# A change to a kernel

A Trainium2 kernel in raw Bass. Each change is traced through the code before it is run; then its result is given, and at the end why.

## The inputs

From the reference program:

~~~python
D_MODEL = 1024
BATCH = 1
SEQ = 512
DEPTH = 2
CHUNK = 64
Q_BLOCK = 128
DSA_Q_BLOCK = 64
ROPE_THETA = 10000.0
HEAD_DIM = 64
LN_EPS = 1e-5
DIFF_HEADS = 4
DIFF_V_DIM = 2 * HEAD_DIM
DSA_HEADS = 8
IDX_HEADS = 4
DSA_TOPK_MAX = 256
IDX_W_SCALE = (IDX_HEADS * HEAD_DIM) ** -0.5
FOX_HEADS = 8
N_BRANCH = 3
BRANCH_WIDTH = 512
N_EXPERTS = 32
N_GROUPS = 4
EXPERTS_PER_GROUP = N_EXPERTS // N_GROUPS
TOP_K = 2
D_EXPERT = 512
MOE_BLOCK = 128
DEEPNORM_ALPHA = (2 * DEPTH) ** 0.25
DEEPNORM_BETA = (8 * DEPTH) ** -0.25
DIFF_QK_WIDTH = DIFF_HEADS * 2 * HEAD_DIM
DIFF_V_WIDTH = DIFF_HEADS * DIFF_V_DIM
DSA_WIDTH = DSA_HEADS * HEAD_DIM
IDX_Q_WIDTH = IDX_HEADS * HEAD_DIM
FOX_WIDTH = FOX_HEADS * HEAD_DIM
IN_SPLITS = (DIFF_QK_WIDTH, DIFF_QK_WIDTH, DIFF_V_WIDTH,
             DSA_WIDTH, DSA_WIDTH, DSA_WIDTH,
             IDX_Q_WIDTH, HEAD_DIM, IDX_HEADS,
             FOX_WIDTH, FOX_WIDTH, FOX_WIDTH, FOX_HEADS,
             N_BRANCH * D_MODEL)
def setup_inputs(seed: int = 0) -> dict:
    key = jax.random.key(seed)
    ks = jax.random.split(key, 20)
    def nrm(k, shape, scale):
        return jax.random.normal(k, shape, jnp.float32) * scale
    x = nrm(ks[0], (BATCH, SEQ, D_MODEL), 1.0)
    offset = jax.random.randint(ks[1], (BATCH, 1), 0, SEQ, dtype=jnp.int32)
    positions = offset + jnp.arange(SEQ, dtype=jnp.int32)[None, :]
    return {
        'x': x,
        'positions': positions,
        'ln_in_g': 1.0 + nrm(ks[2], (D_MODEL,), 0.02),
        'ln_in_b': nrm(ks[3], (D_MODEL,), 0.02),
        'w_in': nrm(ks[4], (DEPTH, D_MODEL, IN_WIDTH), D_MODEL ** -0.5),
        'b_forget': 3.0 + nrm(ks[5], (DEPTH, FOX_HEADS), 0.5),
        'diff_lam': nrm(ks[6], (DEPTH, 4, HEAD_DIM), 0.1),
        'diff_norm_g': 1.0 + nrm(ks[7], (DEPTH, DIFF_V_DIM), 0.02),
        'w_br': nrm(ks[8], (DEPTH, N_BRANCH, BRANCH_WIDTH, D_MODEL),
                    BRANCH_WIDTH ** -0.5 * DEEPNORM_BETA),
        'w_o': nrm(ks[9], (DEPTH, D_MODEL, D_MODEL), D_MODEL ** -0.5 * DEEPNORM_BETA),
        'ln1_g': 1.0 + nrm(ks[10], (DEPTH, D_MODEL), 0.02),
        'ln1_b': nrm(ks[11], (DEPTH, D_MODEL), 0.02),
        'w_router': nrm(ks[12], (D_MODEL, N_EXPERTS), D_MODEL ** -0.5),
        'b_router': nrm(ks[13], (N_EXPERTS,), 0.01),
        'w_gate': nrm(ks[14], (DEPTH, N_EXPERTS, D_MODEL, D_EXPERT), D_MODEL ** -0.5),
        'w_up': nrm(ks[15], (DEPTH, N_EXPERTS, D_MODEL, D_EXPERT), D_MODEL ** -0.5),
        'w_down': nrm(ks[16], (DEPTH, N_EXPERTS, D_EXPERT, D_MODEL),
                      D_EXPERT ** -0.5 * DEEPNORM_BETA),
        'ln2_g': 1.0 + nrm(ks[17], (DEPTH, D_MODEL), 0.02),
        'ln2_b': nrm(ks[18], (DEPTH, D_MODEL), 0.02),
    }
def setup_inputs(seed=0):
    import zlib
    import numpy as np
    out = dict(_drawn_inputs(seed))
    spreads = {}
    factors = {'diff_norm_g': 3.552}
    for name, (base, spread) in spreads.items():
        noise = np.random.default_rng([zlib.crc32(name.encode()), seed]).standard_normal(out[name].shape)
        drawn = base * np.exp(spread * noise) if base else spread * noise
        out[name] = __import__('jax').numpy.asarray(drawn.astype(out[name].dtype))
    for name, factor in factors.items():
        out[name] = (out[name] * factor).astype(out[name].dtype)
    return out
~~~

## The kernel

This version passes the check below. Parts that the changes do not touch are left out, as marked.

~~~python
import math
from contextlib import ExitStack
import numpy as np
import concourse.bass as bass
from concourse import mybir
ALU = mybir.AluOpType
ACT = mybir.ActivationFunctionType
AX = mybir.AxisListType
F32 = mybir.dt.float32
BF16 = mybir.dt.bfloat16
I32 = mybir.dt.int32
F32R = mybir.dt.float32r
U32 = mybir.dt.uint32
P = 128
T = 512
NT = T // P
D = 1024
KD = D // P
DEPTH = 2
# ... lines 20 to 40 left out
PAIRS = 4
NSTEP = PAIRS * NT
Q_ORDER = (0, 3, 1, 2)
CAP = 64
NOV = (2 * T - 1) // CAP
OVQ = (T - 1) // CAP
NBLK = NEXP + NOV
# ... lines 48 to 53 stand in the diff
UNIT = PIECE // 4
# ... lines 55 to 59 left out
    def __init__(self, book, name, sem, turns=NTURN):
        self.book, self.sem, self.turns = book, sem, turns
# ... lines 62 to 64 left out
        book.live[name] = self.n
    def tick(self, key=None, by=1):
        s = self.book.scope
        self.n[s] += by
        if key is not None:
            self.marks[key] = (s, self.n[s])
        return by
# ... lines 72 to 85 left out
    def at(self, key, l=0, i=NTURN - 1):
        s, n = self.marks.get(key, ("pre", 0))
        return self.value(s, n, l, i)
# ... lines 89 to 94 left out
        self.totals, self.marks, self.live, self.where, self.scope = {}, {}, {}, {}, "pre"
# ... lines 96 to 99 left out
class Bank:
    def __init__(self, book, b, tensor, full, read):
        self.t = tensor
        self.full = Signal(book, f"bank{b}", full)
        self.read = read
def trunk(nc, book, ins, out):
# ... lines 106 to 109 left out
    h_rows = nc.dram_tensor("h_rows", [T, D], F32).ap()
    y_halves = nc.dram_tensor("y_halves", [2 * T * 2, D // 2], F32).ap()
    with ExitStack() as ctx:
        def sb(name, shape, dt=F32):
            return ctx.enter_context(nc.sbuf_tensor(name, shape, dt))
        def signal(name, turns=NTURN):
            return Signal(book, name, ctx.enter_context(nc.semaphore(name)), turns)
# ... lines 117 to 122 stand in the diff
        hT_hi, hT_lo = sb("hT_hi", [P, KD, T], F32R), sb("hT_lo", [P, KD, T], F32R)
        w_hi, w_lo = sb("w_hi", [P, 2, UNIT], F32R), sb("w_lo", [P, 2, UNIT], F32R)
        ring = sb("ring", [P, RING, PIECE])
# ... lines 126 to 140 left out
        br = sb("br", [P, NEXP])
# ... lines 142 to 150 left out
        scr = sb("scr", [P, 18176])
        qT = scr[:, 0:2048].rearrange("p (b t) -> p b t", t=T)
        kT = scr[:, 2048:4096].rearrange("p (b t) -> p b t", t=T)
        v = scr[:, 4096:6144].rearrange("p (b t) -> p b t", t=T)
        yT = scr[:, 6144:10240].rearrange("p (b t) -> p b t", t=T)
        iqT = scr[:, 6144:7168].rearrange("p (b t) -> p b t", t=T)
        ikT = scr[:, 7168:7680]
        oT = scr[:, 10240:12288].rearrange("p (b t) -> p b t", t=T)
        pbuf = scr[:, 12288:14336].rearrange("p (n j k) -> p n j k", n=2, j=2)
# ... lines 160 to 166 stand in the diff
        relu = [scr[:, 14336:14848], scr[:, 14848:15360]]
        ffx, ffe = scr[0:8, 15360:15872], scr[0:8, 15872:16384]
        lamv = scr[:, 7680:7936].rearrange("p (a d) -> p a d", d=HD)
        score3 = sb("score3", [P, T])
# ... lines 171 to 199 left out
        both = scr[:, RT + 816:RT + 880].bitcast(BF16).rearrange("p (t e) -> p t e", e=NEXP)
# ... lines 201 to 230 left out
        idle = ctx.enter_context(nc.semaphore("idle"))
# ... lines 232 to 260 left out
        p_ready = signal("p_ready")
# ... lines 262 to 267 stand in the diff
        rows_written = signal("rows_written")
# ... lines 269 to 289 left out
        pieces = ["idx"]
# ... lines 291 to 297 stand in the diff
            return slots[slot].rearrange("p (k c) -> p k c", k=k0)
        IDX_W, IWT, FFT = 424, 32, 64
        idx_cols = ring[:, in_slot["idx"], 0:KD * IDX_W].rearrange("p (k c) -> p k c", c=IDX_W)
        units = [(name, q) for name in pieces if name[1:] != "br" and name[:2] != "wo" for q in range(4)]
        unit_no = {unit: n for n, unit in enumerate(units)}
        def raw_unit(name, q):
            w = cols(in_slot[name])
# ... lines 305 to 320 left out
        def wait_unit_used(eng, name, q, l):
# ... lines 322 to 324 left out
            else:
                b = book.where.get(key, 0)
                eng.wait_ge(bank[b].full.sem, bank[b].full.at(key, l))
        last_reader = {"wo0": ("m", NT - 1, 1), "wo1": ("m", NT - 1, 1)}
# ... lines 329 to 335 stand in the diff
            return Q_ORDER[n % NT]
        def tok(t):
            return slice(t * P, (t + 1) * P)
        with nc.Block() as block:
            def over_load(sp, one, j, b):
                sp.wait_ge(over_y.sem, over_y.value("over", 0, 0, b))
                alone(sp)
                e = sp.value_load(sched[0:1, bass.ds(j + 1, 1)], min_val=0, max_val=NEXP - 1)
                for s, w in enumerate((w_gate, w_up, w_down)):
                    src = w[one, bass.ds(e, 1)].rearrange("o q p c -> p (o q c)")
                    sp.dma_start(ring[:, s, :], src).then_inc(over_w.sem, over_w.tick(by=16))
                sp.wait_ge(over_y.sem, over_y.value("over", 1, 0, b))
                alone(sp)
            def alone(eng):
                eng.sem_inc(idle, 1)
# ... lines 351 to 354 left out
            def overflow(eng, l, body):
# ... lines 356 to 358 left out
                before = eng.snap(blocks_before[eng.engine], min_val=0, max_val=NOV * DEPTH)
# ... lines 360 to 367 left out
            def _(sp):
                book.scope = "pre"
                sp.dma_start(r1.bitcast(I32), positions[0].partition_broadcast(P)).then_inc(
                    pos_land.sem, pos_land.tick("all", 16))
                sp.dma_start(cf[:, :], c_f32).then_inc(pos_land.sem, pos_land.tick("all", 16))
                sp.dma_start(h[:, :, :], x[0].rearrange("(t p) d -> p t d", p=P)).then_inc(
                    x_land.sem, x_land.tick("all", 16))
                for src, dst in ((c_bf16, cb[:, :]),
# ... lines 376 to 379 left out
                    sp.dma_start(dst, src).then_inc(const_land.sem, const_land.tick("all", 16))
                count_blocks(sp)
                with sp.Fori(0, DEPTH) as l:
                    book.scope = "layer"
                    one = bass.ds(l, 1)
                    def multiplied(key, i=NTURN - 1):
                        b = book.where.get(key, 0)
                        sp.wait_ge(bank[b].full.sem, bank[b].full.at(key, l, i))
                        alone(sp)
                    def released(name):
                        if name in last_reader:
                            multiplied(last_reader[name])
                        else:
                            sp.wait_ge(lo_ready.sem, lo_ready.at((name, 3), l))
# ... lines 394 to 400 stand in the diff
                                    (b_forget[one, :].rearrange("o c -> c o"), b_f[FFT:FFT + 8, :]),
                                    (diff_lam[one].rearrange("o a d -> (o a d)").partition_broadcast(P),
                                     lamv[:, :, :].rearrange("p a d -> p (a d)")),
# ... lines 404 to 411 stand in the diff
                                     (w_in[one, :, COL["ik"]:COL["iw"] + 32].rearrange("o (k p) c -> p (o k) c", p=P),
# ... lines 413 to 415 left out
                        elif name[1:] == "br":
                            parts = [(w_br[one, WBR[name[0]]].rearrange("o (k p) c -> p (o k) c", p=P), cols(s, KB))]
                        elif name[:2] == "wo":
# ... lines 419 to 423 left out
                        for src, dst in parts:
                            sp.dma_start(dst, src).then_inc(land[s].sem, land[s].tick(name, 16))
                    def expert_piece(n, key, e):
                        s, m = expert_slot(n // 3, n % 3), n % 3
                        src = (w_gate, w_up, w_down)[m][one, e].rearrange("o q p c -> p (o q c)")
                        sp.dma_start(slots[s], src).then_inc(land[s].sem, land[s].tick(key, 16))
# ... lines 430 to 437 stand in the diff
                    with sp.Fori(0, NTURN - 1) as i:
                        book.scope = "pair"
                        for n in range(3 * EPT):
                            used(n, i)
                            after = n + XRING
                            expert_piece(after % (3 * EPT), None, bass.ds(i * EPT + after // 3, 1))
                    book.scope = "tail"
                    for n in range(3 * EPT - XRING):
                        used(n)
                        after = n + XRING
# ... lines 448 to 451 left out
                    sp.wait_ge(got_used.sem, got_used.at(0, l))
                    alone(sp)
            @block.tensor
            def _(pe):
                mm = nc.tensor.matmul
                turn = {"pj": 0}
                def free(b, l=0, i=0):
                    pe.wait_ge(bank[b].read, bank[b].full.now(l, i))
                def filled(ins, b, key):
                    book.where[key] = b
                    ins.then_inc(bank[b].full.sem, bank[b].full.tick(key))
                def in_sbuf(b, key, l=0, i=NTURN - 1):
                    pe.wait_ge(bank[b].read, bank[b].full.at(key, l, i))
# ... lines 465 to 477 left out
                def split_product(out, a, b, first, last):
                    mm(out, a[0], b[1], start=first, stop=False)
                    mm(out, a[1], b[0], start=False, stop=False)
                    return mm(out, a[0], b[0], start=False, stop=last)
                def unit(name, q, l):
                    pe.wait_ge(lo_ready.sem, lo_ready.at((name, q), l))
                    parts = [unit_part(part, name, q) for part in (w_hi, w_lo)]
                    return lambda k, c=slice(None): [part[:, k, c] for part in parts]
                def hT(k, c=slice(None)):
                    return hT_hi[:, k, c], hT_lo[:, k, c]
                def project(key, l, name, q, b=None):
                    if b is None:
                        b = turn["pj"] % 4
                        turn["pj"] += 1
                    w = unit(name, q, l)
                    free(b, l)
                    for k in range(KD):
                        ins = split_product(bank[b].t, w(k), hT(k), k == 0, k == KD - 1)
                    filled(ins, b, key)
# ... lines 497 to 529 left out
                def queries_keys_values(br, l):
# ... lines 531 to 534 left out
                    first = turn["pj"]
                    turn["pj"] += NT
                    for q in range(4):
                        w = unit(name, q, l)
                        for t in range(NT):
                            b = (first + t) % 4
                            if q == 0:
                                free(b, l)
                            for k in range(2):
                                ins = split_product(bank[b].t, hT(2 * q + k, tok(t)), w(k), q + k == 0, q + k == 4)
                            if q == 3:
                                filled(ins, b, (name, t))
                        if q < 3:
                            ins.then_inc(unit_used.sem, unit_used.tick((name, q)))
# ... lines 549 to 557 stand in the diff
                        pe.wait_ge(keep_ready.sem, keep_ready.at("keep", l))
                    for t in range(NT):
                        in_sbuf(book.where[(br + "v", t)], (br + "v", t), l)
                    def scores(n):
                        p, t = n // NT, tile_of(n)
                        W = width(t)
                        part = br != "s" or t == 0
                        for j in range(2):
                            free(2 * (n % 2) + j, l)
# ... lines 567 to 570 left out
                        for j in range(2):
                            b = 2 * (n % 2) + j
                            o = bank[b].t
                            if br == "f":
                                mm(o[:, 0:W], pick[:, 2 * p + j:2 * p + j + 1].to_broadcast([CROWS, P]), c_parts[:, 0:W], start=False, stop=True)
                            if not part:
                                ins = mm(o[:, 0:W], identb, keep[:, (t - 1) * T:(t - 1) * T + W], start=False,
                                         stop=True)
                            else:
                                ins = mm(o[:, t * P:W], identb, causal_mask if br == "f" else chunk_mask,
                                         start=False, stop=True, skip_group_check=True)
                            filled(ins, b, ("score", br, n, j))
                    def turn_probs(n):
                        t = tile_of(n)
                        pe.wait_ge(p_ready.sem, p_ready.at((br, n), l))
                        for j in range(1 if br == "d" else 2):
                            b = 4 + (n % 2 if br == "d" else j)
                            free(b, l)
                            for k in range(t + 1):
# ... lines 590 to 598 stand in the diff
                            for k in range(t + 1):
                                ins = mm(bank[b].t[:, 0:P], ptb[:, n % 2, k * P:(k + 1) * P], v[:, k, tok(p)],
                                         start=(k == 0), stop=(k == t))
                        else:
                            for j in range(2):
                                in_sbuf(4 + j, ("pt", br, n, j), l)
                                for k in range(t + 1):
                                    ins = mm(bank[b].t[j * HD:(j + 1) * HD, 0:P],
                                             v[:, k, (2 * p + j) * HD:(2 * p + j + 1) * HD],
                                             ptb[:, n % 2, j * 512 + k * P:j * 512 + (k + 1) * P],
# ... lines 609 to 620 stand in the diff
                            values(n - 3)
                        if br == "d" and n >= 4:
# ... lines 623 to 640 stand in the diff
                    landed("wo1", l)
                    for t in range(NT):
                        for half in range(2):
                            b = 4 + (2 * t + half) % 4
                            free(b, l)
                            for k in range(KD):
                                w = cols(in_slot["wo0" if k < KB else "wo1"], KB)
                                ins = mm(bank[b].t, yT[:, k, tok(t)], w[:, k % KB, half * 512:(half + 1) * 512],
                                         start=(k == 0), stop=(k == KD - 1))
# ... lines 650 to 717 left out
                def expert_turn(l, i):
                    def piece_landed(e, m):
                        s, n = expert_slot(e, m), 3 * e + m
                        pe.wait_ge(land[s].sem, land[s].at(("first", n % XRING), l) + i * land[s].total["pair"]
# ... lines 722 to 751 left out
                book.scope = "pre"
# ... lines 753 to 759 stand in the diff
                count_blocks(pe)
                with pe.Fori(0, DEPTH) as l:
                    book.scope = "layer"
                    for b in range(4):
                        pe.wait_ge(bank[b].read, bank[b].full.now(l))
# ... lines 765 to 777 left out
                    for b in range(8):
                        pe.wait_ge(bank[b].read, bank[b].full.now(l))
# ... lines 780 to 782 left out
            def _(act):
                rope_n = [0]
                split = [0]
                def filled(b, key, l=0, i=NTURN - 1):
                    act.wait_ge(bank[b].full.sem, bank[b].full.at(key, l, i))
                def in_sbuf(b, key, l=0, i=NTURN - 1):
                    act.wait_ge(bank[b].read, bank[b].full.at(key, l, i))
                def copy(dst, b, src, scale=1.0):
                    nc.scalar.activation(dst, src, ACT.Copy, scale=scale).then_inc(bank[b].read, 1)
# ... lines 792 to 799 left out
                def split_to(last, l):
                    while split[0] <= unit_no[last]:
                        name, q = units[split[0]]
                        s = in_slot[name]
                        act.wait_ge(land[s].sem, land[s].at(name, l))
                        if split[0] >= 2:
                            wait_unit_used(act, *units[split[0] - 2], l)
                        nc.scalar.activation(unit_part(w_hi, name, q), raw_unit(name, q), ACT.Copy).then_inc(
                            hi_ready.sem, hi_ready.tick((name, q)))
                        split[0] += 1
                def take_z(key, l, scale=1.0, after=None):
                    r = rope_n[0]
                    rope_n[0] += 1
                    b = book.where.get(key, 0)
# ... lines 814 to 816 left out
                    copy(z[r % 2], b, bank[b].t, scale)
                    in_sbuf(b, key, l)
# ... lines 819 to 822 left out
                def take_projections(br, l):
# ... lines 824 to 830 stand in the diff
                            split_to(units[unit_no[key] + 1], l)
                            sc = SCALE if what == "q" else 1.0
                            if br == "f":
                                b = book.where.get(key, 0)
                                filled(b, key, l)
                                copy((qT if what == "q" else kT)[:, n, :], b, bank[b].t, sc)
                            else:
                                take_z(key, l, sc)
                    split_to((br + "v", 3), l)
                    for t in range(NT):
                        b = book.where.get((br + "v", t), 0)
                        filled(b, (br + "v", t), l)
# ... lines 843 to 848 stand in the diff
                            act.wait_ge(max_ready.sem, max_ready.at((br, n), l))
                            if n >= 2:
                                for j in range(1 if br == "d" else 2):
                                    filled(4 + (n % 2 if br == "d" else j), ("pt", br, n - 2, j), l)
                            for j in range(2):
                                b = 2 * (n % 2) + j
# ... lines 855 to 870 stand in the diff
                                                     accum_out=ssq[m % 2]).then_inc(ssq_ready.sem, ssq_ready.tick(m))
                            else:
# ... lines 873 to 891 stand in the diff
                nc.scalar.activation(cos, z[1], ACT.Sin).then_inc(act_seq.sem, act_seq.tick("trig"))
                take_hT("ln0")
                act.wait_ge(const_land.sem, const_land.at("all"))
                nc.scalar.activation(wr_hi[:, 0:KD * NEXP], wr, ACT.Copy).then_inc(wr_hi_ready.sem, wr_hi_ready.tick("wr"))
                count_blocks(act)
                with act.Fori(0, DEPTH) as l:
# ... lines 898 to 907 left out
                    for t in range(1, NT):
                        for hd in range(IDX_H):
# ... lines 910 to 912 left out
                            nc.scalar.activation(relu[m % 2][:, 0:width(t)], bank[hd].t[:, 0:width(t)],
                                                 ACT.Relu).then_inc(bank[hd].read, 1)
# ... lines 915 to 927 left out
                    nc.scalar.activation(affT, bank[4].t[0:NEXP, :], ACT.Sigmoid).then_inc(
# ... lines 929 to 959 left out
            def _(dve):
# ... lines 961 to 965 left out
                def filled(b, key, l=0, i=NTURN - 1):
                    dve.wait_ge(bank[b].full.sem, bank[b].full.at(key, l, i))
                def in_sbuf(b, key, l=0, i=NTURN - 1):
                    dve.wait_ge(bank[b].read, bank[b].full.at(key, l, i))
                def split_to(last, l):
                    while split[0] <= unit_no[last]:
                        name, q = units[split[0]]
                        dve.wait_ge(hi_ready.sem, hi_ready.at((name, q), l))
                        V.tensor_tensor(unit_part(w_lo, name, q), raw_unit(name, q),
                                        unit_part(w_hi, name, q).bitcast(F32), ALU.subtract).then_inc(
                            lo_ready.sem, lo_ready.tick((name, q)))
                        split[0] += 1
                def take_hT(key, t, l):
                    for half in range(2):
                        b = 2 * (t % 2) + half
                        dst = slice(4 * half, 4 * half + 4), tok(t)
                        dve.wait_ge(hT_hi_ready.sem, hT_hi_ready.at((key, t, half), l))
                        V.tensor_tensor(hT_lo[:, dst[0], dst[1]], bank[b].t.rearrange("p (k c) -> p k c", c=P),
                                        hT_hi[:, dst[0], dst[1]].bitcast(F32), ALU.subtract).then_inc(bank[b].read, 1)
# ... lines 985 to 1010 left out
                def rope(r, key, src_key, dst, l):
# ... lines 1012 to 1016 left out
                    V.tensor_tensor(dst, r1, r2, ALU.add).then_inc(roped.sem, roped.tick(("n", r)))
# ... lines 1018 to 1034 left out
                def forget_sums(l):
# ... lines 1036 to 1043 left out
                    for part in range(3):
# ... lines 1045 to 1048 left out
                        V.tensor_copy(c_parts[32 * part:32 * part + 8, :], c_part).then_inc(
                            cum_ready.sem, cum_ready.tick("cum"))
                        dve.wait_ge(cum_ready.sem, cum_ready.now(l))
                def pick_keys(l, n, last):
                    for m in range(n, last):
                        t, r = 1 + m // (TOPK // 8), m % (TOPK // 8)
                        alone(dve)
                        link(V.max(top8, score[t]), l)
                        alone(dve)
                        link(V.match_replace(score[t], top8, score[t], TAKEN), l)
                        if r == TOPK // 8 - 1:
                            V.tensor_scalar(keep[:, (t - 1) * T:(t - 1) * T + width(t)], score[t], 0.5 * TAKEN, NEG,
                                            ALU.is_gt, ALU.mult).then_inc(keep_ready.sem, keep_ready.tick("keep"))
                def lambdas(l):
                    dve.wait_ge(lam_exp.sem, lam_exp.at("lam", l))
                    link(V.tensor_tensor(lamw[:, 6:7], lamw[:, 5:6], lamw[:, 4:5], ALU.subtract), l)
                    V.tensor_tensor(neg_lam, lamw[:, 6:7], laminit[:, 0:1], ALU.subtract).then_inc(
# ... lines 1066 to 1071 stand in the diff
                        filled(b, ("score", br, n, 0), l)
                        filled(b + 1, ("score", br, n, 1), l)
                        V.tensor_reduce(neg_max[n % 2], ps[:, b:b + 2, 0:W], AX.X, ALU.max, negate=True).then_inc(
                            max_ready.sem, max_ready.tick((br, n)))
                    def normalise(n):
# ... lines 1077 to 1080 left out
                        in_sbuf(b, ("score", br, n, 0), l)
                        in_sbuf(b + 1, ("score", br, n, 1), l)
# ... lines 1083 to 1092 left out
                    def take_probs(n):
# ... lines 1094 to 1103 stand in the diff
                                               ALU.mult).then_inc(bank[b].read, 1)
                    for n in range(NSTEP + 3):
                        if n < NSTEP:
                            row_max(n)
                        if 1 <= n < NSTEP + 1:
                            normalise(n - 1)
                        if br != "d" and 2 <= n < NSTEP + 2:
# ... lines 1111 to 1133 stand in the diff
                            b = 4 + (2 * t + half) % 4
                            filled(b, ("m", t, half), l)
                            hh = h[:, t, half * 512:(half + 1) * 512]
                            V.scalar_tensor_tensor(hh, hh, ALPHA, bank[b].t, ALU.mult, ALU.add).then_inc(
                                bank[b].read, 1)
                            in_sbuf(b, ("m", t, half), l)
                    return source
                def route(l):
# ... lines 1142 to 1146 left out
                    V.tensor_copy(aff, bank[6].t[:, 0:P].rearrange("p (t e) -> p t e", e=NEXP)).then_inc(bank[6].read, 1)
# ... lines 1148 to 1202 left out
                    V.tensor_copy(cum, bank[5].t[:, P:P + NEXP]).then_inc(bank[5].read, 1)
# ... lines 1204 to 1247 left out
                def indices(l):
# ... lines 1249 to 1254 left out
                    V.scalar_tensor_tensor(y_at, at, half_less, empty, ALU.add, ALU.add).then_inc(bank[5].read, 1)
# ... lines 1256 to 1290 left out
                V.tensor_tensor(wr_lo[:, 0:KD * NEXP], wr, wr_hi[:, 0:KD * NEXP].bitcast(F32), ALU.subtract).then_inc(
                    wr_ready.sem, wr_ready.tick("wr"))
                for part in (wr_hi, wr_lo):
                    V.memset(part[:, KD * NEXP:WRW].bitcast(F32), 0.0).then_inc(wr_ready.sem, wr_ready.tick("wr"))
# ... lines 1295 to 1298 left out
                with dve.Fori(0, DEPTH) as l:
# ... lines 1300 to 1310 left out
                    V.tensor_scalar(ffx, bank[b_iw].t[FFT:FFT + 8, :], b_f[FFT:FFT + 8, 0:1], None, ALU.add).then_inc(
                        bank[b_iw].read, 1)
                    filled(6, "iw", l)
                    V.tensor_copy(iw[:, :, :], bank[6].t[:, 0:NT * IDX_H].rearrange("p (t c) -> p t c", c=IDX_H)).then_inc(
                        bank[6].read, 1)
                    in_sbuf(6, "iw", l)
# ... lines 1317 to 1321 left out
                        lam_prod.sem, lam_prod.tick("lam"))
# ... lines 1323 to 1329 stand in the diff
                        if br_ != "f":
                            for what, dst in (("q", qT), ("k", kT)):
                                for n in range(KB):
                                    split_to(units[unit_no[br_ + what, n] + 2], l)
                                    rope(r, (br_ + what, n), (br_ + what, n), dst[:, n, :], l)
                                    r += 1
                            split_to((br_ + "g0", 1), l)
# ... lines 1337 to 1342 left out
                    def rows(e, i=0):
                        n = e % 2
                        filled(n, ("x", e), l, i)
                        V.tensor_copy(xT[n], bank[n].t.rearrange("p (k c) -> p k c", c=C)).then_inc(bank[n].read, 1)
                    rows(0)
                    with dve.Fori(0, NTURN) as i:
                        book.scope = "pair"
                        def hidden(e):
# ... lines 1351 to 1353 left out
                            V.tensor_tensor(hid[n], act_g[n], bank[b].t[C:2 * C, :], ALU.mult).then_inc(bank[b].read, 1)
# ... lines 1355 to 1382 left out
            def _(pool):
# ... lines 1384 to 1406 left out
                def gather_rows(n, sig, key=None):
                    pool.indirect_dma_start(
                        out=xin[n], out_offset=None, in_=h_rows,
                        in_offset=bass.IndirectOffsetOnAxis(ap=x_now[n], axis=0),
                        bounds_check=T - 1, oob_is_err=False).then_inc(sig.sem, sig.tick(key, 16))
                def scatter_rows(n, sig, key=None):
                    pool.indirect_dma_start(
                        out=y_halves, out_offset=bass.IndirectOffsetOnAxis(ap=y_now[n], axis=0),
                        in_=ysb[n], in_offset=None,
                        bounds_check=4 * T - 1, oob_is_err=False).then_inc(sig.sem, sig.tick(key, 16))
# ... lines 1417 to 1426 left out
                with pool.Fori(0, DEPTH) as l:
                    book.scope = "layer"
                    for n in range(NSTEP):
# ... lines 1430 to 1434 left out
                        alone(pool)
# ... lines 1436 to 1442 stand in the diff
                    inverse_roots("ln1", l)
# ... lines 1444 to 1456 left out
                    with pool.Fori(0, NTURN) as i:
# ... lines 1458 to 1464 left out
                        def store(e):
                            n = e % 2
                            pool.wait_ge(bank[6 + n].read, bank[6 + n].full.at(("y", e), l, i))
# ... lines 1468 to 1521 left out
    for part in range(3):
# ... lines 1523 to 1541 left out
    book = Book()
# ... lines 1543 to 1552 left out
~~~

## The check

Each version is built for the chip and then run in the instruction-level simulator with its race detector on. The run must end, and the outputs must be finite and agree with the reference within bounds. A version can fail by a data race, a semaphore race, a deadlock, NaN or inf, wrong values, a read of memory that it has not written, or a refusal by the build. The simulator fills memory that was never written with NaN and refuses most reads of bytes that still belong to an earlier tile. The race detector takes semaphore waits and drains, with what follows from them, as order. Queue order serves between TensorE's matmuls and transposes, except in the row-tile case below; on another engine it does not order a compute instruction's write after an earlier compute instruction's read, whatever the distance. It also counts as data races, when nothing orders them, two engines on one PSUM bank and 32-partition quadrant, reads included; two matmuls from different row tiles of one tiling mode into one bank and quadrant; and two Pool instructions in which different Q7 cores both read or both write the same 16 partitions, the cores being counted from each operand's start partition. A wait on an engine's compute instruction covers its earlier compute instructions. Most reads of SBUF or PSUM bytes last written under another tensor's name are refused, padding included.

## Change 1, to the kernel above

~~~diff
--- before.py
+++ after.py
@@ -48,6 +48,7 @@
 EPT = 4
 NTURN = NEXP // EPT
 RING = 4
+MRING = 3
 XRING = RING + 2
 PIECE = 4096
 CROWS = 72
@@ -117,6 +118,10 @@
         ps = ctx.enter_context(nc.psum_tensor("ps", [P, 8, 512], F32))
         bank = [Bank(book, b, ps[:, b, :], ctx.enter_context(nc.semaphore(f"bank{b}_full")),
                      ctx.enter_context(nc.semaphore(f"bank{b}_read"))) for b in range(8)]
+        OB = 8
+        bank += [Bank(book, OB + n, ps[:, 7, n * 256:(n + 1) * 256],
+                      ctx.enter_context(nc.semaphore(f"bank{OB + n}_full")),
+                      ctx.enter_context(nc.semaphore(f"bank{OB + n}_read"))) for n in range(2)]
         h = sb("h", [P, NT, D])
         with nc.sbuf_tensor("xslot", [P, XRING - RING, PIECE], F32) as xslot:
             pass
@@ -160,7 +165,7 @@
         z = [scr[:, 12288:12800], scr[:, 12800:13312]]
         r1, r2 = scr[:, 13312:13824], scr[:, 13824:14336]
         z_turned = [scr[:, 14336:14848], scr[:, 14848:15360]]
-        gate = [scr[:, 12288:12800], scr[:, 12800:13312]]
+        gate = ring[:, MRING, :].rearrange("p (c t) -> p c t", t=T)
         prod = scr[:, 13312:13824]
         ptb = scr[:, 14336:16384].rearrange("p (n w) -> p n w", n=2)
         wr = scr[:, 14336:14336 + KD * NEXP]
@@ -262,6 +267,7 @@
         ssq_ready = signal("ssq_ready")
         rms_ready = signal("rms_ready")
         y_ready = signal("y_ready")
+        gate_ready = signal("gate_ready")
         aff_ready = signal("aff_ready")
         hot_ready = signal("hot_ready")
         index_ready = signal("index_ready")
@@ -291,7 +297,7 @@
         for b in BRANCHES:
             pieces += [b + "q", b + "k", b + "v", b + "g0", b + "g1", b + "br"]
         pieces += ["wo0", "wo1"]
-        in_slot = {name: n % RING for n, name in enumerate(pieces)}
+        in_slot = {name: n % MRING for n, name in enumerate(pieces)}
         slots = [ring[:, s, :] for s in range(RING)]
         slots += [xslot[:, s, :] for s in range(XRING - RING)]
         def cols(slot, k0=KD):
@@ -329,7 +335,7 @@
         for b in BRANCHES:
             last_reader[b + "br"] = ("br", b, KD - 1)
         def expert_slot(e, m):
-            return (1, 2, 3, 0, 4, 5)[(3 * e + m) % XRING]
+            return (0, MRING, 1, 2, 4, 5)[(3 * e + m) % XRING]
         def width(t):
             return (t + 1) * P
         def tile_of(n):
@@ -394,7 +400,7 @@
                             alone(sp)
                     for n, name in enumerate(pieces):
                         s = in_slot[name]
-                        if n == RING:
+                        if n == MRING:
                             sp.wait_ge(h_ready.sem, h_ready.start(l))
                             alone(sp)
                             for src, dst in (
@@ -404,8 +410,8 @@
                                     (c_lam[one, :].rearrange("o c -> (o c)").partition_broadcast(P), laminit[:, :]),
                                     (diff_norm_g[one, :].rearrange("o c -> (o c)").partition_broadcast(P), norm_g[:, :])):
                                 sp.dma_start(dst, src).then_inc(small_land.sem, small_land.tick("all", 16))
-                        if n >= RING:
-                            released(pieces[n - RING])
+                        if n >= MRING:
+                            released(pieces[n - MRING])
                         if name == "idx":
                             parts = [(w_in[one, :, COL["iq"]:COL["iw"]].rearrange("o (k p) c -> p (o k) c", p=P),
                                       idx_cols[:, :, 0:320]),
@@ -430,8 +436,11 @@
                     def used(n, i=NTURN - 1):
                         multiplied(("y", n // 3) if n % 3 == 2 else ("gu", n // 3), i)
                     for n in range(XRING):
-                        if n < RING:
+                        if expert_slot(n // 3, n % 3) < MRING:
                             released([p_ for p_ in pieces if in_slot[p_] == expert_slot(n // 3, n % 3)][-1])
+                        elif n < RING:
+                            sp.wait_ge(y_ready.sem, y_ready.at("y", l))
+                            alone(sp)
                         else:
                             multiplied("router")
                         expert_piece(n, ("first", n), slice(n // 3, n // 3 + 1))
@@ -549,9 +558,6 @@
                 def attention(br, l):
                     if br == "f":
                         pe.wait_ge(cum_ready.sem, cum_ready.at("cum", l))
-                        for t in range(NT):
-                            for what in "qk":
-                                in_sbuf(book.where[(br + what, t)], (br + what, t), l)
                     else:
                         pe.wait_ge(roped.sem, roped.at((br + "k", KB - 1), l))
                     if br == "s":
@@ -590,9 +596,18 @@
                                 ins = nc.tensor.transpose(bank[b].t[:, k * P:(k + 1) * P],
                                                           pbuf[:, n % 2, j, k * P:(k + 1) * P], ident)
                             filled(ins, b, ("pt", br, n, j))
+                    def gate_half(n):
+                        c, part = divmod(n, 2)
+                        w = unit(br + "g" + str(c // 4), c % 4, l)
+                        if part == 0:
+                            free(6, l)
+                        for k in range(part * KD // 2, (part + 1) * KD // 2):
+                            ins = split_product(bank[6].t, w(k), hT(k), k == 0, k == KD - 1)
+                        if part:
+                            filled(ins, 6, ("g", br, c))
                     def values(n):
                         p, t = n // NT, tile_of(n)
-                        b = 6 + n % 2
+                        b = OB + n % 2
                         free(b, l)
                         if br == "d":
                             in_sbuf(4 + n % 2, ("pt", br, n, 0), l)
@@ -609,12 +624,13 @@
                                              start=(k == 0), stop=(k == t))
                         filled(ins, b, ("o", br, n))
                     def turn_normed(n):
-                        b = 6 + n % 2
+                        b = OB + n % 2
                         free(b, l)
                         filled(nc.tensor.transpose(bank[b].t[:, 0:P], onorm[n % 2], ident), b, ("on", n))
                     for n in range(NSTEP + 4):
                         if n < NSTEP:
                             scores(n)
+                            gate_half(n)
                         if 2 <= n < NSTEP + 2:
                             turn_probs(n - 2)
                         if 3 <= n < NSTEP + 3:
@@ -623,18 +639,16 @@
                             turn_normed(n - 4)
                 def gated_output(br, l):
                     for n in (NSTEP - 2, NSTEP - 1):
-                        b = 6 + n % 2
+                        b = OB + n % 2
                         in_sbuf(b, ("on", n) if br == "d" else ("o", br, n), l)
                     landed(br + "br", l)
                     wb = cols(in_slot[br + "br"], KB)
                     for c in range(KD):
-                        b = c % 2
-                        project(("g", br, c), l, br + "g" + str(c // 4), c % 4, b)
-                        free(2 + b, l)
+                        free(c % 4, l)
                         for k in range(KB):
-                            ins = mm(bank[2 + b].t, wb[:, k, c * P:(c + 1) * P], oT[:, k, :], start=(k == 0),
+                            ins = mm(bank[c % 4].t, wb[:, k, c * P:(c + 1) * P], oT[:, k, :], start=(k == 0),
                                      stop=(k == KB - 1))
-                        filled(ins, 2 + b, ("br", br, c))
+                        filled(ins, c % 4, ("br", br, c))
                 def output(l):
                     pe.wait_ge(y_ready.sem, y_ready.at("y", l))
                     landed("wo0", l)
@@ -753,7 +767,7 @@
                 pe.wait_ge(const_land.sem, const_land.at("all"))
                 transpose_h("ln0")
                 pe.wait_ge(wr_ready.sem, wr_ready.at("wr"))
-                for b in range(4, 8):
+                for b in range(4, OB + 2):
                     pe.sem_inc(bank[b].full.sem, bank[b].full.tick())
                     pe.sem_inc(bank[b].read, 1)
                 pe.sem_inc(over_y.sem, over_y.tick())
@@ -824,7 +838,7 @@
                     if br != "f":
                         for c in (KD - 2, KD - 1):
                             before = BRANCHES[BRANCHES.index(br) - 1]
-                            in_sbuf(2 + c % 2, ("br", before, c), l)
+                            in_sbuf(c % 4, ("br", before, c), l)
                     for what in "qk":
                         for n in range(KB):
                             key = (br + what, n)
@@ -843,6 +857,7 @@
                         copy(v[:, t, :], b, bank[b].t)
                     split_to((br + "g0", 1), l)
                 def attention(br, l):
+                    first = unit_no[br + "g0", 0]
                     for n in range(NSTEP + 4):
                         if n < NSTEP:
                             W = width(tile_of(n))
@@ -855,16 +870,19 @@
                                 nc.scalar.activation(pbuf[:, n % 2, j, 0:W], bank[b].t[:, 0:W], ACT.Exp,
                                                      bias=neg_max[n % 2][:, j:j + 1],
                                                      accum_out=psum_row[n % 2][:, j:j + 1]).then_inc(bank[b].read, 1)
+                            if n % 2:
+                                filled(6, ("g", br, n // 2), l)
+                                copy(gate[:, n // 2, :], 6, bank[6].t)
                         if 2 <= n < NSTEP + 2:
                             m = n - 2
                             b = 4 + (m % 2 if br == "d" else 0)
                             filled(b, ("pt", br, m, 0), l)
                             if m >= 2:
-                                filled(6 + m % 2, ("o", br, m - 2), l)
+                                filled(OB + m % 2, ("o", br, m - 2), l)
                             copy(ptb[:, m % 2, 0:width(tile_of(m))], b, bank[b].t[:, 0:width(tile_of(m))])
                         if 3 <= n < NSTEP + 3:
                             m = n - 3
-                            b = 6 + m % 2
+                            b = OB + m % 2
                             filled(b, ("o", br, m), l)
                             if br == "d":
                                 nc.scalar.activation(bank[b].t[:, P:2 * P], bank[b].t[:, 0:P], ACT.Square,
@@ -873,19 +891,20 @@
                                 copy(oT[:, m // NT, tok(tile_of(m))], b, bank[b].t[:, 0:P])
                         if br == "d" and n >= 4:
                             m = n - 4
-                            b = 6 + m % 2
+                            b = OB + m % 2
                             filled(b, ("on", m), l)
                             copy(oT[:, m // NT, tok(tile_of(m))], b, bank[b].t[:, 0:P])
+                        if n < NSTEP and n % 2:
+                            split_to(units[first + min(n // 2 + 2, KD - 1)], l)
                 def gates(br, l):
                     first = unit_no[br + "g0", 0]
+                    in_sbuf(6, ("g", br, KD - 1), l)
+                    alone(act)
                     for c in range(KD):
-                        b = c % 2
-                        split_to(units[min(first + c + 1, len(units) - 1)], l)
-                        filled(b, ("g", br, c), l)
-                        if c >= 2:
-                            in_sbuf(2 + b, ("br", br, c - 2), l)
-                        nc.scalar.activation(gate[b], bank[b].t, ACT.Sigmoid).then_inc(bank[b].read, 1)
-                    split_to(units[min(first + KD + 1, len(units) - 1)], l)
+                        nc.scalar.activation(gate[:, c, :], gate[:, c, :], ACT.Sigmoid).then_inc(
+                            gate_ready.sem, gate_ready.tick((br, c)))
+                        if c in (1, 3):
+                            split_to(units[min(first + KD + c // 2, len(units) - 1)], l)
                 book.scope = "pre"
                 act.wait_ge(angle_ready.sem, angle_ready.at("angles"))
                 nc.scalar.activation(sin, z[0], ACT.Sin).then_inc(act_seq.sem, act_seq.tick())
@@ -1066,6 +1085,7 @@
                         dve_seq.sem, dve_seq.tick())
                     link(V.tensor_scalar(norm_g[:, :], norm_g[:, :], laminit[:, 1:2], None, ALU.mult), l)
                 def attention(br, l):
+                    first = unit_no[br + "g0", 0]
                     def row_max(n):
                         W = width(tile_of(n))
                         b = 2 * (n % 2)
@@ -1094,10 +1114,10 @@
                         W = width(tile_of(n))
                         filled(5, ("pt", br, n, 1), l)
                         if n >= 2:
-                            filled(6 + n % 2, ("o", br, n - 2), l)
+                            filled(OB + n % 2, ("o", br, n - 2), l)
                         V.tensor_copy(ptb[:, n % 2, 512:512 + W], bank[5].t[:, 0:W]).then_inc(bank[5].read, 1)
                     def head_norm(n):
-                        b = 6 + n % 2
+                        b = OB + n % 2
                         dve.wait_ge(rms_ready.sem, rms_ready.at(n, l))
                         filled(b, ("o", br, n), l)
                         V.scalar_tensor_tensor(onorm[n % 2], bank[b].t[:, 0:P], rms[n % 2], norm_g[:, :], ALU.mult,
@@ -1111,23 +1131,25 @@
                             take_probs(n - 2)
                         if br == "d" and n >= 3:
                             head_norm(n - 3)
+                        if 2 <= n < NSTEP and n % 2 == 0:
+                            split_to(units[first + min(n // 2 + 1, KD - 1)], l)
                 def gated_sum(br, l):
                     first = unit_no[br + "g0", 0]
                     for c in range(KD):
-                        b = c % 2
-                        split_to(units[min(first + c + 1, len(units) - 1)], l)
+                        b = c % 4
                         if br == "f":
-                            pick_keys(l, 24 + 3 * c, 27 + 3 * c)
-                        in_sbuf(b, ("g", br, c), l)
-                        filled(2 + b, ("br", br, c), l)
+                            pick_keys(l, 32 + 2 * c, 34 + 2 * c)
+                        dve.wait_ge(gate_ready.sem, gate_ready.at((br, c), l))
+                        filled(b, ("br", br, c), l)
                         dst = yT[:, c, :] if br == BRANCHES[0] else prod
-                        V.tensor_tensor(dst, gate[b], bank[2 + b].t, ALU.mult).then_inc(bank[2 + b].read, 1)
-                        in_sbuf(2 + b, ("br", br, c), l)
+                        V.tensor_tensor(dst, gate[:, c, :], bank[b].t, ALU.mult).then_inc(bank[b].read, 1)
+                        in_sbuf(b, ("br", br, c), l)
                         if br != BRANCHES[0]:
                             V.tensor_tensor(yT[:, c, :], yT[:, c, :], prod, ALU.add).then_inc(
                                 y_ready.sem, y_ready.tick("y"))
                             dve.wait_ge(y_ready.sem, y_ready.now(l))
-                    split_to(units[min(first + KD + 1, len(units) - 1)], l)
+                        if c in (2, 4):
+                            split_to(units[min(first + KD + c // 2 - 1, len(units) - 1)], l)
                 def mixer_rows(l):
                     def source(t):
                         for half in range(2):
@@ -1323,7 +1345,7 @@
                     forget_sums(l)
                     lambdas(l)
                     for m in range(12):
-                        pick_keys(l, 2 * m, 2 * m + 2)
+                        pick_keys(l, 8 * m // 3, 8 * (m + 1) // 3)
                         split_to(units[unit_no["fq", 2] + m], l)
                     r = 3
                     for br_ in BRANCHES:
@@ -1436,7 +1458,7 @@
                         G.tensor_tensor(rms[n % 2], rms_t[n % 2], m_half, ALU.pow).then_inc(
                             rms_ready.sem, rms_ready.tick(n))
                     for n in (NSTEP - 2, NSTEP - 1):
-                        b = 6 + n % 2
+                        b = OB + n % 2
                         pool.wait_ge(bank[b].full.sem, bank[b].full.at(("o", "s", n), l))
                         alone(pool)
                     norm_params("ln1", ln1_g, ln1_b, l)
~~~

### Trace

Step 1. The hunks in order.
- Constants: `MRING = 3`.
- PSUM: `OB = 8`, two extra `Bank` objects that are columns 0:256 and 256:512 of physical bank 7, each with its own semaphores.
- `gate` moves from scr 12288:13312 to ring slot 3, as 8 x 512 columns.
- New signal `gate_ready`.
- `in_slot` becomes modulo 3; `expert_slot` is permuted.
- SP: small loads at n == 3, `released(pieces[n - MRING])`, and expert slot 3 waits for `y_ready`.
- PE: `in_sbuf` on f's q and k removed; new `gate_half` on bank 6; `values` and `turn_normed` move to OB + n % 2; branch products go to banks 0 to 3; the seeding loop reaches bank 9.
- ACT: raw gates are copied from bank 6, `split_to` calls are added, `Sigmoid` runs in place, and output waits move to OB.
- DVE: output waits move to OB, splits are spread, `pick_keys` gets new ranges, and the gated sum uses c % 4.
- Pool: the final wait moves to OB.

Step 2. Ring slots. `pieces` has 1 + 18 + 2 = 21 names. idx, fq, fk take slots 0, 1, 2; fv (n=3) takes slot 0 after idx; fg0 (n=4) takes slot 1 after `released("fq")`; fg1 takes slot 2 after fk; fbr takes slot 0 after fv. At the end sbr is n=18 in slot 0, wo0 is in slot 1 and wo1 in slot 2. Expert pieces 0 to 5 take slots 0, 3, 1, 2, 4, 5. Slots 0, 1, 2 wait for the last piece in each slot, and slot 3 waits for `y_ready.at("y", l)`, the last yT sum, which follows every DVE read of `gate`. Slot 3 is 4096 columns, and `gate` needs 8 x 512 = 4096. The next layer's gate writes come after hT of that layer, hence after the expert loop. The slots close.

Step 3. Unit splits, as a deadlock question. Before f's attention DVE runs m up to 11, reaching unit_no["fq",2] + 11 = 2 + 11 = 13, which is (fg0, 1). ACT also ends at (fg0, 1). In attention, ACT at n=1 copies gate 0 and then splits to first+2, for which unit 0 must be used; PE's `gate_half(1)` has issued `filled(ins, 6, ("g", br, 0))`. DVE at n=2 splits to first+2, and PE needs it at n=4. Middle trip: ACT n=9 reaches first+6, DVE n=10 reaches first+6, PE reads it at n=12. Last: ACT n=11 reaches first+7, DVE n=12 reaches first+7, PE reads it at n=14. Each need precedes its use, so no cycle shows here.

Step 4. Bank 6 and `gate`. `gate_half(0)` does `free(6, l)`, and part 1 finishes k = 4..7 in the same accumulation. Between the parts PE writes banks 4, 5 and 7 only, so no other start flag clears bank 6. ACT's `filled(6, ("g", br, n // 2), l)` precedes its copy, and the next `free(6)` waits for that copy. The in-place Sigmoid follows `in_sbuf(6, ("g", br, KD - 1), l)`, which covers the eight copies. DVE waits for `gate_ready`. Reuse in the next branch: ACT's `in_sbuf(c % 4, ("br", before, c), l)` for c = 6, 7 waits for the DVE reads. This place is ordered.

Step 5. The removed q and k waits. f's q and k copies sit on ACT ahead of the v copies, and the retained `in_sbuf(..., (br + "v", t), l)` waits for the v copies. A wait on an engine's compute instruction covers its earlier compute instructions, so it covers q and k.

Step 6. The two OB objects. Before the change outputs alternated between physical banks 6 and 7, so PE could write one while another engine read the other. Now `ps[:, 7, n * 256:(n + 1) * 256]` puts both in bank 7. The Trainium skill's page "PSUM — Partial Sum Buffer" states that two engines on one bank and quadrant collide even at disjoint columns, and that guarding must be by bank x quadrant. The question is whether PE's `values(n)` is ordered after ACT's read of step n-1, which sits in the other half.

PE side for branch f, n=1, in loop trip 4:
- `scores(4)`: `free` of banks 0 and 1 waits for the exps of step 2, on ACT in trip 2.
- `gate_half(4)`: `free(6)` waits for gate copy 1, made by ACT in trip 3 before the ptb copy.
- `turn_probs(2)`: waits for `p_ready` of step 2, and for banks 4 and 5 of step 1 read.
- `values(1)`: `b = OB + 1 = 9`, and `free(9, l)` waits for bank 9's own earlier readers only. Then `in_sbuf(4 + j, ("pt", br, 1, j), l)` waits for the ptb copies of step 1.

ACT side in trip 3: exps of step 3, gate copy 1, then for m=1 `copy(ptb[:, m % 2, ...], b, ...)`, then for m=0 `filled(8, ("o","f",0))` and `copy(oT[...], 8, bank[8].t[:, 0:P])`. That read of bank 8 comes after the ptb copy PE waited for. Its increment goes to bank 8's `read`, which `values(1)` never waits on. `free(8)` comes only in `values(2)`.

Step 7. Could another chain close it? DVE's `take_probs(1)` waits for `("pt", br, 1, 1)` and feeds bank 5's read; it never waits for ACT's oT copy of step 0. `p_ready` of step 2 descends from exps in ACT trip 2. Exps of step 4 would be after the oT copy in ACT order, but nothing PE waits for in trip 4 descends from them. Thus PE writes bank 7 columns 256:384 while ACT may read columns 0:128. For f the two matmuls go to partitions 0:64 and 64:128 and ACT reads all 128, so every quadrant is shared.

Step 8. Middle and last trips. For n=8 PE is in trip 11, and ACT's oT copy of step 7 follows the ptb copy of step 8 in trip 10: the same gap. For n=15, PE trip 18, ACT copies ptb of 15 and then oT of 14 in trip 17: the same gap. Branch d adds DVE's `head_norm` read against `values` in the other half and, at n = 1, ACT's `ACT.Square` write at `bank[b].t[:, P:2 * P]`. Its columns 128:256 fit the half, so bounds are sound but the bank is shared.

Step 9. Other places. The plain `bank[7]` object, used by `output` with b = 4..7, has counters separate from banks 8 and 9. `y_ready` is later than the output copies, which helps there; the use of bank 7 in left-out lines is not judged. `pick_keys` ranges: the 12 loop trips end at 8 * 12 // 3 = 32, and the gated sum runs 32 + 2c to 34 + 2c, ending at 48; previously 24 + 24 = 48. With c_max = 7 the totals agree. Branch products on banks 0 to 3 wait through `free(c % 4, l)`.

Step 10. Weighing. Values should be right in a plain data-flow sense, and no hang was found. The unordered PE write and ACT read in physical bank 7 exist on every schedule from step 1 of branch f in layer 0, and the detector counts such a pair as a data race. The forecast is a PSUM bank conflict between `values(n)` and the oT copy of step n-1.

Verdict before the run: it fails with a data race (chance of passing: 4 in 100).

### Result

The version failed with a data race.

~~~text
PsumBankConflict: PSUM bank conflict (core 0): PE WRITE(ps) and the earlier Activation READ(ps) both use PSUM bank 7, partitions 0-31, and nothing orders them: the earlier instruction is Activation instruction #85 and engine PE is only synchronized with Activation instructions through #84.
Prior Instruction I-5119 : ACT Activation wait:S[bank8_full]>=R[Activation_tmp_5116] out=[dt.float32@scr_set+10240:[[18176, 128], [1, 128]]] in=[dt.float32@ps_set+3584:[[4096, 128], [1, 128]], 0, 1, 0] func=ActivationFunctionType.Copy  update:S[bank8_read]++1
Current Instruction I-1312 :  PE Matmult wait:S[bank4_read]>=R[PE_tmp_1300] out=[dt.float32@ps_set+3840:[[4096, 64], [1, 128]]] in=[dt.float32@scr_set+15360:[[18176, 128], [1, 128]], dt.float32@scr_set+4096:[[18176, 128], [1, 64]]] start_tensor_calc=True stop_tensor_calc=False tile_size=(128, 64) tile_position=(0, 0) 
~~~

## Trying a fix

Steps 6 to 8 found this fault. Instruction I-5119, ACT #85, reads `ps_set+3584`, bank 8's half; PE's I-1312 writes `ps_set+3840`, bank 9's half, knowing Activation only through #84. A repair can make both bank 7 writers, `values` and `turn_normed`, wait for every bank 7 reader.

~~~diff
--- before.py
+++ after.py
@@ -609,5 +609,6 @@
                         p, t = n // NT, tile_of(n)
                         b = OB + n % 2
-                        free(b, l)
+                        for other in range(7, OB + 2):
+                            free(other, l)
                         if br == "d":
                             in_sbuf(4 + n % 2, ("pt", br, n, 0), l)
@@ -626,5 +627,6 @@
                     def turn_normed(n):
                         b = OB + n % 2
-                        free(b, l)
+                        for other in range(7, OB + 2):
+                            free(other, l)
                         filled(nc.tensor.transpose(bank[b].t[:, 0:P], onorm[n % 2], ident), b, ("on", n))
                     for n in range(NSTEP + 4):
~~~

Each write to physical bank 7 now follows the counted reads under all three names. The new risk is a cycle in branch d: `turn_normed(n-4)` waits for `head_norm(n-3)`, whose chain through `ACT.Square` and Pool, with what ACT and DVE wait for ahead of it, needs only PE work issued earlier, `values(n-3)` being the last of it, so none appears. No semaphore count changes. What remains is a second fault hidden behind the first, in left-out bank 7 uses, the moved gates or the unit splits. Chance of passing: 77 in 100.

The patched version passed the check.

The pass confirms that ordering the bank 7 halves cures the fault, though the patched version was not run on a chip. It gives up the overlap of a write to one half with reads of the other. The try's "both bank 7 writers" is false: `ACT.Square` writes `bank[b].t[:, P:2 * P]`, and `output` reaches bank 7. Its "Each write to physical bank 7 now follows the counted reads under all three names" holds for `output` too, but not through the patch: `output` still calls only `free(b, l)`, and its order after the reads under banks 8 and 9 comes from PE's `in_sbuf` waits in `gated_output`. The try's argument against a cycle in branch d runs through Pool lines that are partly left out; the run ended without a deadlock. The repeated wait on plain bank 7 and the `turn_normed` hunk were not tested alone.

## Why change 1 failed

The deciding rule is in the check's text and in the Trainium skill's "PSUM — Partial Sum Buffer": two engines on one bank and quadrant at once collide, even at disjoint columns, giving error 1004 and mostly wrong reads. Before the change `b = 6 + n % 2` put successive steps in different physical banks. A chip would be harmed whenever the two overlap in time (not run).

The trace in hindsight. The forecast before the run was right, by the real cause. Steps 6 and 7 decided it.

Step 3 is false at unit_no["fq",2] + 11 = "2 + 11 = 13": `units` keeps idx, whose four units come first, so the number is 6 and 6 + 11 = 17, which is (fg0, 1) as named.

Step 4 is false at "PE writes banks 4, 5 and 7 only": `scores(1)` between the two parts writes banks 2 and 3. None is bank 6, so its conclusion holds.

Step 8's clash in branch d was not shown by a run; the patched version orders it through the waits in `values` and `turn_normed`. Step 9 left plain `bank[7]` in unseen lines open. The patched version waits for its counted reads as well, and whether that wait was needed is not settled. Step 2 took s as the last branch, though `BRANCHES` is not printed.

To carry over. When a change splits one PSUM bank into column halves with their own semaphores, check each engine's accesses to one half, reads included, against the other engines' accesses to the other half, since ordering must hold per bank and quadrant.
